# A change to a kernel

A Trainium2 kernel in Tile for eight cores. Each change is traced through the code before it is run; then its result is given, and at the end why.

## The inputs

From the reference program:

~~~python
D_MODEL = 1024
BATCH = 1
SEQ = 2048
DEPTH = 1
CTX_LEN = 256
GRID_W = 64
MIX_WIDTH = D_MODEL
CONV_WIDTH = MIX_WIDTH // 2
RG_WIDTH = MIX_WIDTH - CONV_WIDTH
CONV_K = 31
CONV_PAD = (CONV_K - 1) // 2
RG_CONV_K = 4
RG_PAD_L = RG_CONV_K // 2
RG_PAD_R = RG_CONV_K - 1 - RG_PAD_L
RG_HEADS = 8
RG_HEAD_DIM = RG_WIDTH // RG_HEADS
RG_C = 8.0
FFN_DIM = ((11 * D_MODEL // 4 + 127) // 128) * 128
FFN_CONV_K = 3
N_MOD = 6
LN_EPS = 1e-5
DEEPNORM_ALPHA = (2.0 * DEPTH) ** 0.25
DEEPNORM_BETA = (8.0 * DEPTH) ** -0.25
COL_CONV_GATE = CONV_WIDTH
COL_RG_X = 2 * CONV_WIDTH
COL_RG_GATE = 2 * CONV_WIDTH + RG_WIDTH
IN_COLS = 2 * CONV_WIDTH + 2 * RG_WIDTH
kernel_name = "hybrid_conformer_rglru_dit_trunk"
~~~

The reference program's inputs, by name, type and shape, before any split over the cores:

~~~text
x: bfloat16 [1, 2048, 1024]
c: bfloat16 [1, 1024]
ctx: bfloat16 [1, 256, 1024]
c_ctx: bfloat16 [1024]
w_ada: bfloat16 [1, 1024, 6144]
b_ada: bfloat16 [1, 6144]
w_in: bfloat16 [1, 1024, 2048]
conv_w: bfloat16 [1, 31, 512]
conv_b: bfloat16 [1, 512]
conv_ln_g: bfloat16 [1, 512]
conv_ln_b: bfloat16 [1, 512]
rg_conv_w: bfloat16 [1, 4, 512]
rg_conv_b: bfloat16 [1, 512]
rg_wa: bfloat16 [1, 2, 8, 64, 64]
rg_ba: bfloat16 [1, 2, 512]
rg_wx: bfloat16 [1, 2, 8, 64, 64]
rg_bx: bfloat16 [1, 2, 512]
rg_lambda: bfloat16 [1, 2, 512]
w_out: bfloat16 [1, 1024, 1024]
ln1_g: bfloat16 [1, 1024]
ln1_b: bfloat16 [1, 1024]
ffn_up: bfloat16 [1, 1024, 5632]
ffn_dw: bfloat16 [1, 3, 3, 5632]
ffn_dw_b: bfloat16 [1, 5632]
ffn_down: bfloat16 [1, 2816, 1024]
ln2_g: bfloat16 [1, 1024]
ln2_b: bfloat16 [1, 1024]
~~~

## The kernel

This version passes the check below.

~~~python
from concourse import bass, mybir
from concourse.masks import make_identity
BF = mybir.dt.bfloat16
F32 = mybir.dt.float32
A = mybir.ActivationFunctionType
O = mybir.AluOpType
E = mybir.EngineType
G = [list(range(8))]
ALPHA = 2.0 ** 0.25
EPS = 1e-5
DBG = None
def input_shard_spec():
    s8 = ("core_a", "core_b", "hbm")
    return {
        "x": (None, s8, None),
        "ctx": (None, s8, None),
        "conv_w": (None, None, s8),
        "conv_b": (None, s8),
        "rg_conv_w": (None, None, s8),
        "rg_conv_b": (None, s8),
        "rg_wa": (None, None, s8, None, None),
        "rg_ba": (None, None, s8),
        "rg_wx": (None, None, s8, None, None),
        "rg_bx": (None, None, s8),
        "rg_lambda": (None, None, s8),
    }
def kernel(tc, ins, outs):
    nc = tc.nc
    with tc.manual_schedule(engines={E.PE, E.Activation, E.DVE, E.Pool}):
        body(tc, nc, ins, outs[0])
def body(tc, nc, ins, out):
    def dbg(name, ap):
        if DBG is None:
            return
        d = nc.dram_tensor(name, list(ap.shape), ap.dtype)
        nc.sync.dma_start(out=d[tuple(slice(None) for _ in ap.shape)], in_=ap)
        DBG.append(name)
    def xchg(dst, items):
        with tc.collective(replica_groups=G, shared_outs=[dst], sems=1) as cc:
            (r,) = cc.sems
            tot = 0
            for o, i, form, pat, sizes in items:
                tot += cc.remote_dma_broadcast_einops(o, i, remote_sem=r, sizes=sizes, **{form: pat})
            cc.wait_inc(r, tot, acquire=[dst])
    def a2a(dst, o, i):
        xchg(dst, [(o, i, "rearrange", "R p S c -> S p R c", None)])
    def gather(dst, o, i):
        xchg(dst, [(o, i, "repeat", "R p f -> S p R f", None)])
    pid = nc.sync.partition_id()
    mm = nc.tensor.matmul
    with (
        tc.sbuf_pool(name="const", bufs=1) as cp,
        tc.psum_pool(name="psum", bufs=1) as pp,
    ):
        def bank(i, dt=F32, shape=None):
            return pp.tile(shape or [128, 512], dt, name=f"pb{i}", tag=f"pb{i}")
        def hold(ap):
            nc.vector.memset(ap, 0.0)
        ident = cp.tile([128, 128], BF, name="ident")
        make_identity(nc, ident[:])
        eps = cp.tile([128, 1], F32, name="eps")
        nc.vector.memset(eps[:], EPS)
        ones_bd = cp.tile([128, 128], BF, name="ones_bd")
        nc.vector.memset(ones_bd[:], 0.0)
        nc.vector.memset(ones_bd[0:64, 0:64], 1.0 / 512)
        nc.vector.memset(ones_bd[64:128, 64:128], 1.0 / 512)
        id64 = cp.tile([128, 64], BF, name="id64")
        nc.vector.tensor_tensor(id64[:], ident[:, 0:64], ident[:, 64:128], O.add)
        id32 = cp.tile([128, 32], BF, name="id32")
        nc.vector.tensor_tensor(id32[:], id64[:, 0:32], id64[:, 32:64], O.add)
        WU = cp.tile([128, 8, 704], BF, name="WU")
        DW = cp.tile([128, 6, 9, 32], BF, name="DW")
        DWB = cp.tile([128, 4, 6], F32, name="DWB")
        P3c = cp.tile([128, 32], F32, name="P3c")
        A2 = cp.tile([128, 8, 4], F32, name="A2")
        A2f = A2[:].rearrange("p r b -> p (r b)")
        LT = cp.tile([128, 2, 1024], BF, name="LT")
        LTd = cp.tile([128, 2, 512], BF, name="LTd")
        h2s = cp.tile([128, 2, 8, 128], BF, name="h2s")
        xr1 = cp.tile([128, 2, 1024], BF, name="xr1")
        A2b = cp.tile([128, 32], BF, name="A2b")
        junk = cp.tile([128, 1], F32, name="junk")
        def warm(func):
            nc.scalar.activation(junk[:], eps[:], func)
        with tc.sbuf_pool(name="mix", bufs=1) as mp:
            cin = mp.tile([128, 2, 8], BF, name="cin")
            nc.scalar.dma_start(out=cin[:, 0, :], in_=ins["c"][0, :].rearrange("(p j) -> p j", j=8))
            nc.scalar.dma_start(out=cin[:, 1, :], in_=ins["c_ctx"][:].rearrange("(p j) -> p j", j=8))
            wada_src = ins["w_ada"][0].rearrange("(p j) n -> p j n", j=8)
            wadaA = mp.tile([128, 8, 256], BF, name="wadaA")
            nc.sync.dma_start(out=wadaA[:], in_=wada_src[:, :, bass.ds(pid * 256, 256)])
            PbA = mp.tile([2, 128], BF, name="PbA")
            nc.sync.dma_start(
                out=PbA[:], in_=ins["b_ada"][:, bass.ds(pid * 256, 256)].rearrange("o (m n) -> (o m) n", m=2)
            )
            x_sb = mp.tile([128, 2, 1024], BF, name="x_sb", tag="x_sb")
            for h in range(2):
                nc.scalar.dma_start(
                    out=x_sb[64 * h : 64 * h + 64, :, :],
                    in_=ins["x"][0, 128 * h : 128 * h + 128, :].rearrange("(q t) d -> t q d", q=2),
                )
            ctx_sb = mp.tile([32, 1024], BF, name="ctx_sb")
            nc.scalar.dma_start(out=ctx_sb[:], in_=ins["ctx"][0])
            warm(A.Silu)
            win = [mp.tile([128, 8, 512], BF, name=f"win{i}", tag=f"win{i}") for i in range(4)]
            win_src = ins["w_in"][0].rearrange("(k p) n -> p k n", p=128)
            def load_win(i, n):
                c0 = 256 * n
                nc.sync.dma_start(
                    out=win[i][:, :, c0 : c0 + 256], in_=win_src[:, :, 512 * i + c0 : 512 * i + c0 + 256]
                )
            load_win(2, 0)
            P1 = mp.tile([40, 128], BF, name="P1")
            P1d = P1[:].rearrange("r (q c) -> r q c", q=2)
            nc.gpsimd.dma_start(out=P1d[31:35], in_=ins["rg_conv_w"][0].unsqueeze(1).to_broadcast([4, 2, 64]))
            nc.gpsimd.dma_start(out=P1d[36:37], in_=ins["rg_conv_b"][:].unsqueeze(1).to_broadcast([1, 2, 64]))
            nc.gpsimd.dma_start(out=P1d[37:38], in_=ins["rg_ba"][:])
            nc.gpsimd.dma_start(out=P1d[38:39], in_=ins["rg_bx"][:])
            nc.gpsimd.dma_start(out=P1d[39:40], in_=ins["rg_lambda"][:])
            nc.gpsimd.dma_start(out=P1d[35:36], in_=ins["conv_b"][:].unsqueeze(1).to_broadcast([1, 2, 64]))
            nc.gpsimd.dma_start(out=P1d[0:31], in_=ins["conv_w"][0].unsqueeze(1).to_broadcast([31, 2, 64]))
            XL = mp.tile([128, 2056], BF, name="XL")
            XC = mp.tile([128, 264], BF, name="XC")
            nc.gpsimd.memset(XL[:, 0:2], 0.0)
            nc.gpsimd.memset(XL[:, 2048:2056], 0.0)
            nc.gpsimd.memset(XC[:, 0:2], 0.0)
            nc.gpsimd.memset(XC[:, 256:264], 0.0)
            U = mp.tile([128, 8, 158], BF, name="U")
            nc.gpsimd.memset(U[0:64, 0, 0:15], 0.0)
            nc.gpsimd.memset(U[64:128, 7, 143:158], 0.0)
            WA = mp.tile([128, 2, 128], BF, name="WA")
            nc.vector.memset(WA[:], 0.0)
            WAc = mp.tile([128, 2, 64], BF, name="WAc")
            wadaB = mp.tile([128, 8, 512], BF, name="wadaB")
            P3 = mp.tile([32, 128], BF, name="P3")
            P3a = mp.tile([4, 128], BF, name="P3a")
            P2 = mp.tile([9, 2, 352], BF, name="P2")
            PB = mp.tile([6, 128], BF, name="PB")
            nc.gpsimd.memset(PB[:], 0.0)
            def load_wadaB():
                hold(wadaB[:, 0, 0:512:256])
                for n in range(2):
                    c0 = 256 * n
                    nc.sync.dma_start(
                        out=wadaB[:, :, c0 : c0 + 256], in_=wada_src[:, :, bass.ds(2048 + c0 + pid * 512, 256)]
                    )
                nc.sync.dma_start(
                    out=P3a[:],
                    in_=ins["b_ada"][:, bass.ds(2048 + pid * 512, 512)].rearrange("o (m n) -> (o m) n", m=4),
                )
            def load_params():
                hold(P3[0:8, 0:2])
                for i, nm in enumerate(["ln1_g", "ln1_b"]):
                    nc.sync.dma_start(out=P3[8 * i : 8 * i + 8, :], in_=ins[nm][0, :].rearrange("(k p) -> k p", p=128))
                for i, nm in enumerate(["conv_ln_g", "conv_ln_b"]):
                    nc.sync.dma_start(
                        out=P3[16 + 8 * i : 24 + 8 * i, :].rearrange("r (q c) -> r q c", q=2),
                        in_=ins[nm][0, :].rearrange("(r c) -> r c", c=64).unsqueeze(1).to_broadcast([8, 2, 64]),
                    )
                nc.sync.dma_start(
                    out=P2[:],
                    in_=ins["ffn_dw"][0].rearrange("a b (g c) -> (a b) g c", g=2)[:, :, bass.ds(pid * 352, 352)],
                )
                for g in range(2):
                    b_src = ins["ffn_dw_b"]
                    nc.sync.dma_start(
                        out=PB[3 * g : 3 * g + 2, :],
                        in_=b_src[0, bass.ds(2816 * g + pid * 352, 256)].rearrange("(i c) -> i c", c=128),
                    )
                    nc.sync.dma_start(
                        out=PB[3 * g + 2 : 3 * g + 3, 0:96], in_=b_src[:, bass.ds(2816 * g + 256 + pid * 352, 96)]
                    )
            wo_src = ins["w_out"][0].rearrange("(r p) d -> p r d", p=64)
            WO = {}
            def load_wo(i, t):
                WO[i] = mp.tile([128, 4, 1024], BF, name=f"WO{i}", tag=t)
                hold(WO[i][:, 0, 0:2])
                for q in range(2):
                    nc.sync.dma_start(out=WO[i][64 * q : 64 * q + 64], in_=wo_src[:, 4 * i : 4 * i + 4, :])
            up_src = ins["ffn_up"][0].rearrange("(k p) (g n) -> p k g n", p=128, g=2)
            def load_late():
                hold(WU[:, 0, 0:704:64])
                for g in range(2):
                    for c0, n, d0 in ((0, 256, 256 * g), (256, 64, 512 + 64 * g), (320, 32, 640 + 32 * g)):
                        nc.sync.dma_start(out=WU[:, :, d0 : d0 + n], in_=up_src[:, :, g, bass.ds(pid * 352 + c0, n)])
                hold(LT[:, :, 0])
                for i, nm in enumerate(["ln1_g", "ln1_b"]):
                    nc.sync.dma_start(out=LT[:, i, :], in_=ins[nm][:, :].to_broadcast([128, 1024]))
            cc16 = mp.tile([128, 2, 8], BF, name="cc16")
            nc.scalar.activation(cc16[:], cin[:], A.Silu)
            ptb = bank(3, BF, [128, 1024])
            nc.tensor.transpose(ptb[:, 0:2], PbA[:], ident[0:2, 0:2])
            bA = mp.tile([128, 2], F32, name="bA")
            nc.vector.tensor_copy(bA[:], ptb[:, 0:2])
            a1p = bank(4)
            for m in range(2):
                for j in range(8):
                    mm(
                        a1p[:, 2 * m : 2 * m + 2],
                        lhsT=wadaA[:, j, 128 * m : 128 * m + 128],
                        rhs=cc16[:, :, j],
                        start=j == 0,
                        stop=j == 7,
                    )
            a1 = mp.tile([128, 4], F32, name="a1")
            for m in range(2):
                nc.vector.tensor_scalar(a1[:, 2 * m : 2 * m + 2], a1p[:, 2 * m : 2 * m + 2], bA[:, m : m + 1], None, O.add)
            A1 = mp.tile([128, 8, 4], F32, name="A1")
            gather(A1[:], A1[:], a1[:])
            hold(win[2][:, 0, 256:258])
            load_win(2, 1)
            hold(WAc[:, :, 0])
            for g, nm in enumerate(["rg_wa", "rg_wx"]):
                nc.sync.dma_start(out=WAc[:, g, :], in_=ins[nm][0, :, 0].rearrange("d i j -> (d i) j"))
            for i in (1, 0):
                hold(win[i][:, 0, 0:512:256])
                for n in range(2):
                    load_win(i, n)
            A1f = A1[:].rearrange("p r (b c) -> p (r b) c", b=2)
            warm(A.Softplus)
            xT = mp.tile([128, 8, 2, 128], BF, name="xT")
            ctxT = mp.tile([128, 8, 32], BF, name="ctxT")
            for q in range(2):
                tp = bank(q, BF, [128, 8, 128])
                for k in range(8):
                    nc.tensor.transpose(tp[:, k, :], x_sb[:, q, 128 * k : 128 * k + 128], ident[:])
                for h in range(2):
                    nc.vector.tensor_copy(xT[:, :, h, 64 * q : 64 * q + 64], tp[:, :, 64 * h : 64 * h + 64])
            tpc = bank(2, BF, [128, 8, 128])
            for k in range(8):
                nc.tensor.transpose(tpc[:, k, 0:32], ctx_sb[:, 128 * k : 128 * k + 128], ident[0:32, 0:32])
            nc.vector.tensor_copy(ctxT[:], tpc[:, :, 0:32])
            hT = mp.tile([128, 8, 2, 144], BF, name="hT")
            nc.vector.tensor_scalar(A1f[:, 8:16, :], A1f[:, 8:16, :], 1.0, None, O.add)
            for k in range(8):
                o, i = hT[:, k, :, 0:128], xT[:, k]
                if k % 3 == 2:
                    nc.scalar.activation(o, i, A.Identity, scale=A1f[:, 8 + k, 0:1], bias=A1f[:, k, 0:1])
                else:
                    nc.vector.tensor_scalar(o, i, A1f[:, 8 + k, 0:1], A1f[:, k, 0:1], O.mult, O.add)
            ctm = mp.tile([128, 8, 32], BF, name="ctm")
            nc.gpsimd.tensor_tensor(ctm[:], ctxT[:], A1f[:, 8:16, 1:2].to_broadcast([128, 8, 32]), O.mult)
            for h in range(2):
                nc.gpsimd.tensor_tensor(
                    hT[:, :, h, 128:144],
                    ctm[:, :, 16 * h : 16 * h + 16],
                    A1f[:, 0:8, 1:2].to_broadcast([128, 8, 16]),
                    O.add,
                )
            for n in range(4):
                mm(bank(6 + n % 2)[:], lhsT=ident[:], rhs=x_sb[:, 0, 0:512], start=True, stop=True)
            rx = mp.tile([128, 8, 144], BF, name="rx")
            for g, (s0, n) in enumerate(((0, 3), (3, 3), (6, 2))):
                ps = bank(g)
                pv = ps[:, 0:432].rearrange("p (s c) -> p s c", s=3)
                for s in range(n):
                    w0 = 64 * (s0 + s)
                    for k in range(8):
                        for h in range(2):
                            mm(
                                pv[64 * h : 64 * h + 64, s, :],
                                lhsT=win[2][:, k, w0 : w0 + 64],
                                rhs=hT[:, k, h, :],
                                start=k == 0,
                                stop=k == 7,
                            )
                nc.scalar.copy(rx[:, s0 : s0 + n, :], pv[:, 0:n, :])
            pat = "R (h p) S c -> S p R h c"
            with tc.collective(replica_groups=G, shared_outs=[XL[:], XC[:]], sems=1) as cc:
                (r,) = cc.sems
                tot = 0
                for o in range(2):
                    for t, n, c0, cn in ((XC, 256, 128, 16), (XL, 2048, 0, 128)):
                        tot += cc.remote_dma_broadcast_einops(
                            t[64 * o : 64 * o + 64, 2 - o : n + 2 - o].rearrange("p (R h c) -> p R h c", R=8, h=2),
                            rx[:, :, c0 : c0 + cn],
                            remote_sem=r,
                            rearrange=pat,
                            sizes={"h": 2},
                        )
                cc.wait_inc(r, tot, acquire=[XL[:], XC[:]])
            pt1 = bank(5, BF, [128, 1024])
            nc.tensor.transpose(pt1[:, 0:40], P1[:], ident[0:40, 0:40])
            P1c = mp.tile([128, 40], F32, name="P1c")
            nc.vector.tensor_copy(P1c[:], pt1[:, 0:40])
            CW = mp.tile([128, 2, 64], BF, name="CW")
            for p in range(2):
                for o in range(2):
                    sl = slice(64 * o, 64 * o + 64)
                    c = 31 + 2 * p + o
                    nc.vector.tensor_scalar(CW[sl, p, :], id64[sl, :], P1c[sl, c : c + 1], None, O.mult)
            sp = mp.tile([128, 4], F32, name="sp")
            nc.scalar.activation(sp[:, 0:1], P1c[:, 39:40], A.Softplus, scale=-1.0)
            warm(A.Tanh)
            nc.vector.tensor_scalar(sp[:, 1:2], sp[:, 0:1], -4.0, None, O.mult)
            nc.vector.tensor_scalar(sp[:, 2:3], sp[:, 0:1], 4.0, None, O.mult)
            hb2 = mp.tile([128, 2], F32, name="hb2")
            nc.vector.tensor_scalar(hb2[:], P1c[:, 37:39], 0.5, None, O.mult)
            for d in range(2):
                sl = slice(64 * d, 64 * d + 64)
                nc.vector.tensor_copy(WA[sl, :, sl], WAc[sl])
            ax = mp.tile([128, 2, 1024], BF, name="ax")
            nc.vector.tensor_scalar(ax[:], x_sb[:], ALPHA, None, O.mult)
            CD = mp.tile([128, 31, 64], BF, name="CD")
            nc.vector.scalar_tensor_tensor(
                CD[:],
                id64[:].unsqueeze(1).to_broadcast([128, 31, 64]),
                0.5,
                P1c[:, 0:31].unsqueeze(2).to_broadcast([128, 31, 64]),
                O.mult,
                O.mult,
            )
            us = mp.tile([128, 8, 128], BF, name="us")
            tg = mp.tile([128, 8, 128], BF, name="tg")
            def proj_h(w, half, b, mid=None):
                ps = bank(b).rearrange("p (s c) -> p s c", s=4)
                for s in range(4):
                    if s == 2 and mid is not None:
                        mid()
                    w0 = 64 * (4 * half + s)
                    for k in range(8):
                        for h in range(2):
                            mm(
                                ps[64 * h : 64 * h + 64, s, :],
                                lhsT=win[w][:, k, w0 : w0 + 64],
                                rhs=hT[:, k, h, 0:128],
                                start=k == 0,
                                stop=k == 7,
                            )
                return ps
            def cg(half):
                ps = proj_h(1, half, 3 + half)
                nc.scalar.activation(tg[:, 4 * half : 4 * half + 4, :], ps, A.Tanh, scale=0.5)
            def cv(half, mid):
                ps = proj_h(0, half, 5 + half, mid)
                sl = slice(4 * half, 4 * half + 4)
                nc.vector.scalar_tensor_tensor(us[:, sl, :], tg[:, sl, :], 1.0, ps, O.add, O.mult)
            pgate = {}
            def gate_mm(half):
                pg = bank(5 + half).rearrange("p (s c) -> p s c", s=4)
                for s in range(4):
                    w0 = 64 * (4 * half + s)
                    for k in range(8):
                        for q in range(2):
                            mm(
                                pg[64 * q : 64 * q + 64, s, :],
                                lhsT=win[3][:, k, w0 : w0 + 64],
                                rhs=hT[:, k, :, 64 * q : 64 * q + 64],
                                start=k == 0,
                                stop=k == 7,
                            )
                pgate[half] = pg
            L = 2304
            xr = mp.tile([128, L], BF, name="xr")
            ta = mp.tile([128, L], F32, name="ta")
            av = mp.tile([128, L], F32, name="av")
            u1 = mp.tile([128, L], BF, name="u1")
            hs = mp.tile([128, L], BF, name="hs")
            chunks = [(0, 256)] + [(256 + 512 * c, 512) for c in range(4)]
            A2s, TI = {}, {}
            def rg_conv(c):
                c0, n = chunks[c]
                src, t0, T = (XC, 0, 256) if c0 == 0 else (XL, c0 - 256, 2048)
                pc = bank((0, 1, 0, 1, 0)[c])
                for p in range(2):
                    f = src[:, t0 + 2 * p : t0 + 2 * p + n]
                    e = T - t0 + 2 * p
                    b = src[:, e - n : e][:, ::-1]
                    mm(pc[0:64, 0:n], lhsT=CW[:, p, :], rhs=f, start=p == 0, stop=p == 1)
                    mm(pc[64:128, 0:n], lhsT=CW[:, p, :], rhs=b, start=p == 0, stop=p == 1)
                sl = slice(c0, c0 + n)
                nc.vector.tensor_scalar(xr[:, sl], pc[:, 0:n], P1c[:, 36:37], None, O.add)
            def rg_gates(c):
                c0, n = chunks[c]
                sl = slice(c0, c0 + n)
                pa = bank((2, 3, 2, 0, 2)[c])
                px = bank((7, 4, 7, 1, 7)[c])
                mm(pa[:, 0:n], lhsT=WA[:, 0, :], rhs=xr[:, sl], start=True, stop=True)
                mm(px[:, 0:n], lhsT=WA[:, 1, :], rhs=xr[:, sl], start=True, stop=True)
                nc.scalar.activation(ta[:, sl], pa[:, 0:n], A.Tanh, scale=0.5, bias=hb2[:, 0:1])
                ti = TI[c] = mp.tile([128, 512], BF, name="ti", bufs=3)
                nc.scalar.activation(ti[:, 0:n], px[:, 0:n], A.Tanh, scale=0.5, bias=hb2[:, 1:2])
                nc.scalar.activation(av[:, sl], ta[:, sl], A.Exp, scale=sp[:, 1:2], bias=sp[:, 1:2])
                a2 = A2s[c] = mp.tile([128, 512], F32, name="a2", bufs=2)
                nc.gpsimd.tensor_tensor(a2[:, 0:n], av[:, sl], av[:, sl], O.mult)
                nc.scalar.activation(ta[:, sl], ta[:, sl], A.Tanh, scale=sp[:, 2:3], bias=sp[:, 2:3])
            def rg_u(c):
                c0, n = chunks[c]
                sl = slice(c0, c0 + n)
                nc.vector.scalar_tensor_tensor(u1[:, sl], TI[c][:, 0:n], 1.0, xr[:, sl], O.add, O.mult)
                nc.vector.scalar_tensor_tensor(ta[:, sl], A2s[c][:, 0:n], 1.0, ta[:, sl], O.add, O.mult)
            def rg_scan(c):
                c0, n = chunks[c]
                sl = slice(c0, c0 + n)
                sq = mp.tile([128, 512], BF, name="sq", bufs=5)
                nc.scalar.activation(sq[:, 0:n], ta[:, sl], A.Sqrt, scale=0.25)
                e = nc.vector if c < 2 else nc.gpsimd
                e.tensor_tensor(u1[:, sl], u1[:, sl], sq[:, 0:n], O.mult)
                init = 0.0 if c0 == 0 else hs[:, c0 - 1 : c0]
                nc.vector.tensor_tensor_scan(hs[:, sl], av[:, sl], u1[:, sl], init, O.mult, O.add)
            cps = []
            def conv_taps(k0, k1):
                if not cps:
                    cps.extend([bank(3), bank(4)])
                for k in range(k0, k1):
                    for h in range(2):
                        for q in range(2):
                            mm(
                                cps[h][64 * q : 64 * q + 64, :],
                                lhsT=CD[64 * h : 64 * h + 64, k, :],
                                rhs=U[64 * h : 64 * h + 64, :, 64 * q + k : 64 * q + k + 64],
                                start=k == 0,
                                stop=k == 30,
                            )
            def ada2():
                pb = bank(4, BF, [128, 1024])
                nc.tensor.transpose(pb[:, 32:36], P3a[:], ident[0:4, 0:4])
                a2p = bank(6)
                for m in range(4):
                    for j in range(8):
                        mm(
                            a2p[:, m : m + 1],
                            lhsT=wadaB[:, j, 128 * m : 128 * m + 128],
                            rhs=cc16[:, 0:1, j],
                            start=j == 0,
                            stop=j == 7,
                        )
                P3b = mp.tile([128, 4], F32, name="P3b")
                nc.vector.tensor_copy(P3b[:], pb[:, 32:36])
                a2c = mp.tile([128, 4], F32, name="a2c")
                nc.vector.tensor_tensor(a2c[:], a2p[:, 0:4], P3b[:], O.add)
                gather(A2[:], A2[:], a2c[:])
            G1r = mp.tile([128, 1024], BF, name="G1r")
            G2r = cp.tile([128, 1024], BF, name="G2r")
            def bcast_row(o, c0, bs):
                for e in range(2):
                    pg = bank(bs[e])
                    for k in range(4):
                        c = c0 + 4 * e + k
                        mm(
                            pg[:, 128 * k : 128 * k + 128],
                            lhsT=A2b[:, c : c + 1].to_broadcast([128, 128]),
                            rhs=ident[:],
                            start=True,
                            stop=True,
                        )
                    nc.vector.tensor_copy(o[:, 512 * e : 512 * e + 512], pg[:])
            def fold(e, i, j):
                e.tensor_tensor(WO[i][:, j], WO[i][:, j], G1r[:], O.mult)
            DWc = cp.tile([128, 6, 10], F32, name="DWc")
            DWn = mp.tile([128, 6], F32, name="DWn")
            def dw_params():
                P2x = mp.tile([9, 2, 128], BF, name="P2x")
                nc.vector.tensor_copy(P2x[:, 0, :].rearrange("p (g c) -> p g c", g=2), P2[:, :, 256:320])
                for o in range(2):
                    nc.vector.tensor_copy(
                        P2x[:, 1, 64 * o : 64 * o + 64].rearrange("p (g c) -> p g c", g=2), P2[:, :, 320:352]
                    )
                pb = bank(7, BF, [128, 1024])
                blocks = [P2[:, 0, 0:128], P2[:, 0, 128:256], P2[:, 1, 0:128], P2[:, 1, 128:256], P2x[:, 0, :], P2x[:, 1, :]]
                for b in range(6):
                    nc.tensor.transpose(pb[:, 10 * b : 10 * b + 9], blocks[b], ident[0:9, 0:9])
                nc.tensor.transpose(pb[:, 64:70], PB[:], ident[0:6, 0:6])
                nc.tensor.transpose(pb[:, 96:128], P3[:], ident[0:32, 0:32])
                nc.vector.tensor_copy(DWc[:, :, 0:9], pb[:, 0:60].rearrange("p (b r) -> p b r", r=10)[:, :, 0:9])
                nc.vector.tensor_copy(DWn[:], pb[:, 64:70])
                nc.vector.tensor_copy(P3c[:], pb[:, 96:128])
            def u_halo():
                nc.vector.tensor_copy(U[64:128, :, 0:15], U[0:64, :, 128:143])
                nc.vector.tensor_copy(U[0:64, :, 143:158], U[64:128, :, 15:30])
                nc.vector.tensor_copy(U[0:64, 1:8, 0:15], U[64:128, 0:7, 128:143])
                nc.vector.tensor_copy(U[64:128, 0:7, 143:158], U[0:64, 1:8, 15:30])
            cg(0)
            cg(1)
            rg_conv(0)
            load_wadaB()
            hold(win[3][:, 0, 0:2])
            load_win(3, 0)
            rg_conv(1)
            rg_gates(0)
            cv(0, lambda: (rg_gates(1), rg_u(0)))
            rg_conv(2)
            cv(1, lambda: (rg_u(1), rg_gates(2)))
            a2a(U[:], U[:, :, 15:143], us[:])
            rg_conv(3)
            gate_mm(0)
            rg_gates(3)
            rg_u(2)
            rg_conv(4)
            ada2()
            rg_u(3)
            rg_gates(4)
            u_halo()
            hold(win[3][:, 0, 256:258])
            load_win(3, 1)
            load_params()
            load_wo(2, "win2")
            load_wo(3, "win1")
            load_wo(0, "win0")
            conv_taps(0, 8)
            nc.vector.tensor_copy(A2b[:], A2f)
            bcast_row(G1r[:], 0, (0, 1))
            rg_u(4)
            conv_taps(8, 16)
            gate_mm(1)
            for j in range(4):
                fold(nc.vector, 2, j)
            conv_taps(16, 31)
            warm(A.Sqrt)
            for c in range(5):
                rg_scan(c)
            yv = mp.tile([128, 8, 2, 64], BF, name="yv")
            nc.scalar.activation(
                yv[:, :, 0, :], cps[0][:].rearrange("p (s t) -> p s t", s=8), A.Identity, bias=P1c[:, 35:36]
            )
            nc.vector.tensor_scalar(
                yv[:, :, 1, :], cps[1][:].rearrange("p (s t) -> p s t", s=8), P1c[:, 35:36], None, O.add
            )
            YC = mp.tile([128, 8, 128], BF, name="YC")
            a2a(YC[:], YC[:], yv[:].rearrange("p s h t -> p s (h t)"))
            load_wo(1, "win3")
            for j in range(2):
                fold(nc.gpsimd, 3, j)
            bcast_row(G2r[:], 24, (2, 7))
            dw_params()
            warm(A.Gelu_apprx_tanh)
            gate = mp.tile([128, 8, 128], BF, name="gate")
            for half in range(2):
                sl = slice(4 * half, 4 * half + 4)
                nc.scalar.activation(gate[:, sl, :], pgate[half], A.Gelu_apprx_tanh)
            ysq = mp.tile([128, 8, 128], BF, name="ysq")
            hsum = mp.tile([128, 8, 128], BF, name="hsum")
            fw = hs[:, 256:L].rearrange("p (b sh q t) -> p b sh q t", b=2, sh=8, q=2)
            bw = hs[:, 256:L][:, ::-1].rearrange("p (b sh q t) -> p b sh q t", b=2, sh=8, q=2)
            for b in range(2):
                ph = bank(b)
                for q in range(2):
                    mm(ph[64 * q : 64 * q + 64, :], lhsT=ident[:, 0:64], rhs=fw[:, b, :, q, :], start=True, stop=False)
                for q in range(2):
                    mm(ph[64 * q : 64 * q + 64, :], lhsT=ident[:, 64:128], rhs=bw[:, b, :, q, :], start=False, stop=True)
                nc.scalar.copy(hsum[:, 4 * b : 4 * b + 4, :], ph[:].rearrange("p (s c) -> p s c", s=4))
            YH = mp.tile([128, 8, 128], BF, name="YH")
            a2a(YH[:], YH[:], hsum[:])
            warm(A.Sqrt)
            for j in range(2, 4):
                fold(nc.gpsimd, 3, j)
            for j in range(4):
                fold(nc.vector, 0, j)
            nc.vector.tensor_tensor(ysq[:], YC[:], YC[:], O.mult)
            st = bank(2)
            for r in range(8):
                mm(st[:, 0:128], lhsT=ones_bd[:], rhs=YC[:, r, :], start=r == 0, stop=r == 7)
            st2 = bank(7)
            for j in range(2):
                fold(nc.vector, 1, j)
            for r in range(8):
                mm(st2[:, 0:128], lhsT=ones_bd[:], rhs=ysq[:, r, :], start=r == 0, stop=r == 7)
            yrg = mp.tile([128, 8, 128], BF, name="yrg")
            for half in range(2):
                sl = slice(4 * half, 4 * half + 4)
                nc.vector.tensor_tensor(yrg[:, sl], YH[:, sl], gate[:, sl], O.mult)
            t1p = [[bank(0), bank(1)], [bank(3), bank(4)]]
            for q in range(2):
                for dh in range(2):
                    mm(
                        t1p[q][dh][:],
                        lhsT=ident[:],
                        rhs=ax[:, q, 512 * dh : 512 * dh + 512],
                        start=True,
                        stop=False,
                        skip_group_check=True,
                    )
            def w_out(r, last=False):
                y = yrg if r >= 8 else ycv
                for dh in range(2):
                    for q in range(2):
                        mm(
                            t1p[q][dh][:],
                            lhsT=y[64 * q : 64 * q + 64, r % 8, :],
                            rhs=WO[r // 4][64 * q : 64 * q + 64, r % 4, 512 * dh : 512 * dh + 512],
                            start=False,
                            stop=last,
                            skip_group_check=True,
                        )
            for r in range(8, 16):
                w_out(r)
            m2 = mp.tile([128, 128], F32, name="m2")
            nc.scalar.activation(m2[:], st[:, 0:128], A.Square)
            var = mp.tile([128, 128], F32, name="var")
            nc.vector.scalar_tensor_tensor(var[:], m2[:], -1.0, st2[:, 0:128], O.mult, O.add)
            nc.scalar.activation(var[:], var[:], A.Sqrt, bias=eps[:])
            warm(A.Silu)
            rsb = mp.tile([128, 128], BF, name="rsb")
            with nc.allow_low_precision(reason="the factor multiplies a bf16 operand"):
                nc.vector.reciprocal(rsb[:], var[:])
            nm = mp.tile([128, 128], BF, name="nm")
            nc.vector.scalar_tensor_tensor(nm[:], st[:, 0:128], -1.0, rsb[:], O.mult, O.mult)
            yn = mp.tile([128, 8, 128], BF, name="yn")
            ycv = mp.tile([128, 8, 128], BF, name="ycv")
            for r0 in range(0, 8, 2):
                sl = slice(r0, r0 + 2)
                nc.vector.tensor_tensor(yn[:, sl], YC[:, sl], rsb[:].unsqueeze(1).to_broadcast([128, 2, 128]), O.mult)
                nc.vector.tensor_tensor(yn[:, sl], yn[:, sl], nm[:].unsqueeze(1).to_broadcast([128, 2, 128]), O.add)
            for r in range(8):
                nc.scalar.activation(
                    ycv[:, r, :], yn[:, r, :], A.Silu, scale=P3c[:, 16 + r : 17 + r], bias=P3c[:, 24 + r : 25 + r]
                )
            warm(A.Sqrt)
            for j in range(2, 4):
                fold(nc.vector, 1, j)
            dbg("ycv", ycv[:])
            dbg("yrg", yrg[:])
            hg = cp.tile([128, 8], F32, name="hg")
            hb = cp.tile([128, 8], F32, name="hb")
            nc.vector.scalar_tensor_tensor(hg[:], A2f[:, 16:24], 1.0, P3c[:, 0:8], O.add, O.mult)
            nc.vector.scalar_tensor_tensor(hb[:], A2f[:, 16:24], 1.0, P3c[:, 8:16], O.add, O.mult)
            nc.vector.tensor_tensor(hb[:], hb[:], A2f[:, 8:16], O.add)
            load_late()
            for sg in range(4):
                for i in range(4):
                    p = 32 * ((i + sg) % 4)
                    nc.gpsimd.tensor_copy(DWB[p : p + 32, sg, :], DWn[32 * i : 32 * i + 32, :])
            for r in range(8):
                w_out(r, r == 7)
            bst = cp.tile([128, 2, 2, 6], F32, name="bst")
            mv = cp.tile([128, 2, 2], F32, name="mv")
            sd = cp.tile([128, 2, 3], F32, name="sd")
            xh = cp.tile([128, 2, 1024], BF, name="xh")
            def stats(q):
                for dh in range(2):
                    nc.vector.bn_stats(bst[:, q, dh, :], t1p[q][dh][:])
                nc.vector.bn_aggr(mv[:, q, :], bst[:, q])
                nc.scalar.activation(sd[:, q, 0:1], mv[:, q, 1:2], A.Sqrt, bias=eps[:])
            def inv(q):
                nc.vector.reciprocal(sd[:, q, 1:2], sd[:, q, 0:1])
                nc.vector.scalar_tensor_tensor(sd[:, q, 2:3], mv[:, q, 0:1], -1.0, sd[:, q, 1:2], O.mult, O.mult)
            def norm(q):
                nc.scalar.activation(xh[:, q, 512:1024], t1p[q][1][:], A.Identity, scale=sd[:, q, 1:2], bias=sd[:, q, 2:3])
                nc.vector.tensor_scalar(xh[:, q, 0:512], t1p[q][0][:], sd[:, q, 1:2], sd[:, q, 2:3], O.mult, O.add)
            def h2_out(q):
                tp = [bank((2, 6)[q] + d, BF, [128, 4, 128]) for d in ((0, 3) if q == 0 else (0, 1))]
                for k in range(8):
                    nc.tensor.transpose(tp[k // 4][:, k % 4, :], xh[:, q, 128 * k : 128 * k + 128], ident[:])
                for k in range(8):
                    o, i = h2s[:, q, k, :], tp[k // 4][:, k % 4, :]
                    if k >= 4:
                        nc.scalar.activation(o, i, A.Identity, scale=hg[:, k : k + 1], bias=hb[:, k : k + 1])
                    else:
                        nc.vector.tensor_scalar(o, i, hg[:, k : k + 1], hb[:, k : k + 1], O.mult, O.add)
            stats(0)
            inv(0)
            norm(0)
            h2_out(0)
            stats(1)
            inv(1)
            norm(1)
            h2_out(1)
        with tc.sbuf_pool(name="ffn", bufs=1) as fp:
            HH = [fp.tile([128, 8, 512], BF, name="H2", tag="H2", bufs=4) for _ in range(4)]
            order = (0, 2, 1, 3)
            H2 = {}
            def h2_gather(n):
                i = order[n]
                v = HH[n][:].rearrange("p R (k c) -> p R k c", k=8)
                H2[i] = v
                xchg(v, [(v, h2s[:, i % 2, :, 64 * (i // 2) : 64 * (i // 2) + 64], "repeat", "R p k t -> S p R k t", None)])
            h2_gather(0)
            z = [fp.tile([128, 34, 66], BF, name=f"z{b}") for b in range(5)]
            zs = fp.tile([128, 18, 66], BF, name="zs")
            for t in z:
                nc.gpsimd.memset(t[:, 0, :], 0.0)
                nc.gpsimd.memset(t[:, 33, :], 0.0)
                nc.gpsimd.memset(t[:, :, 0:1], 0.0)
                nc.gpsimd.memset(t[:, :, 65:66], 0.0)
            nc.gpsimd.memset(zs[:], 0.0)
            for n in range(1, 4):
                h2_gather(n)
            for b in range(6):
                nc.gpsimd.tensor_tensor(
                    DW[:, b],
                    id32[:].unsqueeze(1).to_broadcast([128, 9, 32]),
                    DWc[:, b, 0:9].unsqueeze(2).to_broadcast([128, 9, 32]),
                    O.mult,
                )
            nc.vector.tensor_scalar(LT[:], LT[:], ALPHA, None, O.mult)
            for q in range(2):
                nc.gpsimd.tensor_tensor(xr1[:, q], xh[:, q], LT[:, 0, :], O.mult)
                nc.gpsimd.tensor_tensor(xr1[:, q], xr1[:, q], LT[:, 1, :], O.add)
            XR = fp.tile([128, 4, 512], BF, name="XR")
            for h in range(2):
                for e in range(2):
                    nc.sync.dma_start(
                        out=XR[64 * e : 64 * e + 64, 2 * h : 2 * h + 2],
                        in_=xr1[64 * h : 64 * h + 64, :, 512 * e : 512 * e + 512],
                    )
            act = [fp.tile([128, 8, 256], BF, name=f"act{b}") for b in range(3)]
            actR = [fp.tile([128, 8, 256], BF, name=f"actR{b}") for b in range(3)]
            WD = fp.tile([128, 3, 8, 1024], BF, name="WD")
            zero = fp.tile([128, 32], BF, name="zero")
            nc.gpsimd.memset(zero[:], 0.0)
            for n in range(8):
                mm(bank(3 + n % 2)[:], lhsT=ident[:], rhs=xh[:, 0, 0:512], start=True, stop=True)
            cnt = [0]
            def evac(o, i):
                cnt[0] += 1
                if cnt[0] % 2:
                    nc.scalar.copy(o, i)
                else:
                    nc.vector.tensor_copy(o, i)
            for n, i in enumerate(order):
                for b in range(5):
                    ps = bank((6 * n + b) % 8)
                    for k in range(8):
                        mm(
                            ps[:],
                            lhsT=WU[:, k, 128 * b : 128 * b + 128],
                            rhs=H2[i][:, :, k, :],
                            start=k == 0,
                            stop=k == 7,
                        )
                    evac(z[b][:, 1 + i : 33 : 4, 1:65], ps[:].rearrange("p (R t) -> p R t", R=8))
                ps = bank((6 * n + 5) % 8)
                for k in range(8):
                    for rg in range(2):
                        mm(
                            ps[64 * rg : 64 * rg + 64, 0:256],
                            lhsT=WU[:, k, 640:704],
                            rhs=H2[i][:, 4 * rg : 4 * rg + 4, k, :],
                            start=k == 0,
                            stop=k == 7,
                        )
                evac(zs[:, 1 + i : 17 : 4, 1:65], ps[:, 0:256].rearrange("p (R t) -> p R t", R=4))
                if n == 0:
                    hold(LTd[:, :, 0])
                    for i, nm in enumerate(["ln2_g", "ln2_b"]):
                        for e in range(2):
                            nc.sync.dma_start(
                                out=LTd[64 * e : 64 * e + 64, i],
                                in_=ins[nm][:, 512 * e : 512 * e + 512].to_broadcast([64, 512]),
                            )
                if n == 1:
                    hold(WD[:, :, :, 0])
                    wd_src = ins["ffn_down"][0].rearrange("(R q) d -> q R d", R=8)
                    for b in range(3):
                        for p in range(4):
                            i = (p + 3 * (pid // 2)) % 4
                            if b == 2:
                                i = i % 3
                            nc.sync.dma_start(
                                out=WD[32 * p : 32 * p + 32, b], in_=wd_src[bass.ds(128 * b + i * 32, 32)]
                            )
                if n == 3:
                    nc.vector.tensor_copy(zs[0:64, 17, 1:65], zs[64:128, 1, 1:65])
                    nc.vector.tensor_copy(zs[64:128, 0, 1:65], zs[0:64, 16, 1:65])
                if n >= 2:
                    for x in range(12 * (n - 2), 12 * (n - 1)):
                        e = nc.vector if x % 3 == 0 else nc.gpsimd
                        e.tensor_tensor(WD[:, x // 8, x % 8], WD[:, x // 8, x % 8], G2r[:], O.mult)
            def tile_mm(ps, sg, i, zt, zg, db, tap, r0):
                dy, dx = divmod(tap, 3)
                p, q = 32 * ((i + sg) % 4), 32 * zg
                mm(
                    ps[sg][p : p + 32, :],
                    lhsT=DW[q : q + 32, db, tap, :],
                    rhs=zt[q : q + 32, r0 + dy : r0 + dy + 8, dx : dx + 64],
                    start=tap == 0,
                    stop=tap == 8,
                )
            def conv_block(b, b0):
                ps = [bank(b0 + i) for i in range(4)]
                for tap in range(9):
                    for sg in range(4):
                        for i in range(4):
                            tile_mm(ps, sg, i, z[b], i, b, tap, 8 * sg)
                return ps
            def conv_rest(gate, b0):
                ps = [bank(b0 + i) for i in range(4)]
                for sg in range(4):
                    p = 32 * ((3 + sg) % 4)
                    mm(ps[sg][p : p + 32, :], lhsT=zero[p : p + 32, :], rhs=z[4][p : p + 32, 0:8, 0:64], start=True, stop=True)
                for tap in range(9):
                    for sg in range(4):
                        for i in range(2):
                            tile_mm(ps, sg, i, z[4], 2 * gate + i, 4, tap, 8 * sg)
                    for sg in range(4):
                        tile_mm(ps, sg, 2, zs, 2 * (sg // 2) + gate, 5, tap, 8 * (sg % 2))
                return ps
            def gelu(pg, b, sg):
                ge = fp.tile([128, 512], BF, name="ge", bufs=6)
                nc.scalar.activation(ge[:], pg[sg][:], A.Gelu_apprx_tanh, bias=DWB[:, sg, 3 + b : 4 + b])
                return ge
            def gmul(pu, b, sg, ge):
                nc.vector.scalar_tensor_tensor(
                    act[b][:, 2 * sg : 2 * sg + 2, :].rearrange("p c t -> p (c t)"),
                    pu[sg][:],
                    DWB[:, sg, b : b + 1],
                    ge[:],
                    O.add,
                    O.mult,
                )
            warm(A.Gelu_apprx_tanh)
            for b in range(3):
                pg = conv_block(2 + b, 0) if b < 2 else conv_rest(1, 0)
                ges = [gelu(pg, b, i) for i in range(4)]
                pu = conv_block(b, 4) if b < 2 else conv_rest(0, 4)
                for i in range(4):
                    gmul(pu, b, i, ges[i])
                a2a(actR[b][:], actR[b][:], act[b][:])
            warm(A.Sqrt)
            dn = {}
            def down(i, b, first=False, last=False):
                if first:
                    dn[i] = bank(i)
                    mm(dn[i][:], lhsT=ident[:], rhs=XR[:, i], start=True, stop=False, skip_group_check=True)
                for r in range(8):
                    for e in range(2):
                        mm(
                            dn[i][64 * e : 64 * e + 64, :],
                            lhsT=actR[b][:, r, 64 * i : 64 * i + 64],
                            rhs=WD[:, b, r, 512 * e : 512 * e + 512],
                            start=False,
                            stop=last and r == 7,
                            skip_group_check=True,
                        )
            ov = out[0].rearrange("(R i t) (e f) -> i e t R f", i=4, t=64, e=2)
            def finish(i, t):
                bs = fp.tile([128, 6], F32, name="bs", bufs=2)
                v2 = fp.tile([128, 8], F32, name="v2", bufs=2)
                nc.vector.bn_stats(bs[:], t)
                nc.vector.bn_aggr(v2[:, 0:2], bs[:])
                nc.vector.tensor_scalar(v2[:, 2:4], v2[:, 0:2], 0.5, None, O.mult)
                nc.vector.scalar_tensor_tensor(v2[:, 3:4], v2[:, 0:1], v2[:, 2:3], v2[:, 3:4], O.mult, O.add)
                nc.vector.tensor_copy(v2[0:64, 4:6], v2[64:128, 2:4])
                nc.vector.tensor_copy(v2[64:128, 4:6], v2[0:64, 2:4])
                nc.vector.tensor_tensor(v2[:, 4:6], v2[:, 4:6], v2[:, 2:4], O.add)
                nc.vector.scalar_tensor_tensor(v2[:, 5:6], v2[:, 4:5], v2[:, 4:5], v2[:, 5:6], O.mult, O.subtract)
                nc.scalar.activation(v2[:, 6:7], v2[:, 5:6], A.Sqrt, bias=eps[:], scale=-1.0)
                fs = fp.tile([128, 512], BF, name="fs", bufs=2)
                ft = fp.tile([128, 512], F32, name="ft", bufs=2)
                nc.vector.tensor_scalar(v2[:, 7:8], v2[:, 4:5], -1.0, None, O.mult)
                nc.vector.scalar_tensor_tensor(ft[:], t, v2[:, 7:8], LTd[:, 0], O.add, O.mult)
                nc.vector.reciprocal(v2[:, 6:7], v2[:, 6:7])
                nc.vector.scalar_tensor_tensor(fs[:], ft[:], v2[:, 6:7], LTd[:, 1], O.mult, O.add)
                FN = fp.tile([128, 8, 512], BF, name="FN", tag="H2", bufs=4)
                gather(FN[:], FN[:], fs[:])
                for e in range(2):
                    nc.sync.dma_start(out=ov[i, e], in_=FN[64 * e : 64 * e + 64])
            for i in range(2):
                down(i, 0, first=True)
                down(i, 1)
            for i in range(2):
                down(i, 2, last=True)
                finish(i, dn[i][:])
            for i in range(2, 4):
                down(i, 0, first=True)
                down(i, 1)
                down(i, 2, last=True)
                finish(i, dn[i][:])
~~~

## The check

Each version is built for the chip and then run in the instruction-level simulator with its race detector on. The run must end, and the outputs must be finite and agree with the reference within bounds. A version can fail by a data race, a semaphore race, a deadlock, NaN or inf, wrong values, a read of memory that it has not written, or a refusal by the build. The simulator fills memory that was never written with NaN and refuses most reads of bytes that still belong to an earlier tile. Tile gives a tile its slot at its first write; tiles of one tag take their slots in the order in which the code first writes them, while other ready work may be reordered; a deadlock over slots is found when the kernel is built.

## Change 1, to the kernel above

~~~diff
--- before.py
+++ after.py
@@ -82,6 +82,9 @@
         junk = cp.tile([128, 1], F32, name="junk")
         def warm(func):
             nc.scalar.activation(junk[:], eps[:], func)
+        def heat(n, bs):
+            for i in range(n):
+                mm(bank(bs[i % 2])[:], lhsT=ident[:], rhs=h2s[:, 0, 0:4, :], start=True, stop=True)
         with tc.sbuf_pool(name="mix", bufs=1) as mp:
             cin = mp.tile([128, 2, 8], BF, name="cin")
             nc.scalar.dma_start(out=cin[:, 0, :], in_=ins["c"][0, :].rearrange("(p j) -> p j", j=8))
@@ -247,7 +250,7 @@
                     A1f[:, 0:8, 1:2].to_broadcast([128, 8, 16]),
                     O.add,
                 )
-            for n in range(4):
+            for n in range(5):
                 mm(bank(6 + n % 2)[:], lhsT=ident[:], rhs=x_sb[:, 0, 0:512], start=True, stop=True)
             rx = mp.tile([128, 8, 144], BF, name="rx")
             for g, (s0, n) in enumerate(((0, 3), (3, 3), (6, 2))):
@@ -483,13 +486,9 @@
             cv(1, lambda: (rg_u(1), rg_gates(2)))
             a2a(U[:], U[:, :, 15:143], us[:])
             rg_conv(3)
+            rg_u(2)
             gate_mm(0)
             rg_gates(3)
-            rg_u(2)
-            rg_conv(4)
-            ada2()
-            rg_u(3)
-            rg_gates(4)
             u_halo()
             hold(win[3][:, 0, 256:258])
             load_win(3, 1)
@@ -497,32 +496,31 @@
             load_wo(2, "win2")
             load_wo(3, "win1")
             load_wo(0, "win0")
-            conv_taps(0, 8)
+            rg_conv(4)
+            conv_taps(0, 1)
+            rg_gates(4)
+            conv_taps(1, 4)
+            rg_u(3)
+            ada2()
+            rg_u(4)
+            conv_taps(4, 16)
             nc.vector.tensor_copy(A2b[:], A2f)
             bcast_row(G1r[:], 0, (0, 1))
-            rg_u(4)
-            conv_taps(8, 16)
             gate_mm(1)
-            for j in range(4):
-                fold(nc.vector, 2, j)
             conv_taps(16, 31)
             warm(A.Sqrt)
             for c in range(5):
                 rg_scan(c)
             yv = mp.tile([128, 8, 2, 64], BF, name="yv")
-            nc.scalar.activation(
-                yv[:, :, 0, :], cps[0][:].rearrange("p (s t) -> p s t", s=8), A.Identity, bias=P1c[:, 35:36]
-            )
-            nc.vector.tensor_scalar(
-                yv[:, :, 1, :], cps[1][:].rearrange("p (s t) -> p s t", s=8), P1c[:, 35:36], None, O.add
-            )
+            for h in range(2):
+                nc.scalar.activation(
+                    yv[:, :, h, :], cps[h][:].rearrange("p (s t) -> p s t", s=8), A.Identity, bias=P1c[:, 35:36]
+                )
             YC = mp.tile([128, 8, 128], BF, name="YC")
             a2a(YC[:], YC[:], yv[:].rearrange("p s h t -> p s (h t)"))
             load_wo(1, "win3")
             for j in range(2):
                 fold(nc.gpsimd, 3, j)
-            bcast_row(G2r[:], 24, (2, 7))
-            dw_params()
             warm(A.Gelu_apprx_tanh)
             gate = mp.tile([128, 8, 128], BF, name="gate")
             for half in range(2):
@@ -545,14 +543,15 @@
             for j in range(2, 4):
                 fold(nc.gpsimd, 3, j)
             for j in range(4):
-                fold(nc.vector, 0, j)
+                fold(nc.vector, 2, j)
             nc.vector.tensor_tensor(ysq[:], YC[:], YC[:], O.mult)
+            dw_params()
             st = bank(2)
             for r in range(8):
                 mm(st[:, 0:128], lhsT=ones_bd[:], rhs=YC[:, r, :], start=r == 0, stop=r == 7)
             st2 = bank(7)
             for j in range(2):
-                fold(nc.vector, 1, j)
+                fold(nc.vector, 0, j)
             for r in range(8):
                 mm(st2[:, 0:128], lhsT=ones_bd[:], rhs=ysq[:, r, :], start=r == 0, stop=r == 7)
             yrg = mp.tile([128, 8, 128], BF, name="yrg")
@@ -586,6 +585,8 @@
                 w_out(r)
             m2 = mp.tile([128, 128], F32, name="m2")
             nc.scalar.activation(m2[:], st[:, 0:128], A.Square)
+            for j in range(2, 4):
+                fold(nc.vector, 0, j)
             var = mp.tile([128, 128], F32, name="var")
             nc.vector.scalar_tensor_tensor(var[:], m2[:], -1.0, st2[:, 0:128], O.mult, O.add)
             nc.scalar.activation(var[:], var[:], A.Sqrt, bias=eps[:])
@@ -606,7 +607,7 @@
                     ycv[:, r, :], yn[:, r, :], A.Silu, scale=P3c[:, 16 + r : 17 + r], bias=P3c[:, 24 + r : 25 + r]
                 )
             warm(A.Sqrt)
-            for j in range(2, 4):
+            for j in range(4):
                 fold(nc.vector, 1, j)
             dbg("ycv", ycv[:])
             dbg("yrg", yrg[:])
@@ -652,9 +653,11 @@
             norm(0)
             h2_out(0)
             stats(1)
+            heat(8, (0, 1))
             inv(1)
             norm(1)
             h2_out(1)
+            bcast_row(G2r[:], 24, (0, 1))
         with tc.sbuf_pool(name="ffn", bufs=1) as fp:
             HH = [fp.tile([128, 8, 512], BF, name="H2", tag="H2", bufs=4) for _ in range(4)]
             order = (0, 2, 1, 3)
@@ -698,8 +701,7 @@
             WD = fp.tile([128, 3, 8, 1024], BF, name="WD")
             zero = fp.tile([128, 32], BF, name="zero")
             nc.gpsimd.memset(zero[:], 0.0)
-            for n in range(8):
-                mm(bank(3 + n % 2)[:], lhsT=ident[:], rhs=xh[:, 0, 0:512], start=True, stop=True)
+            heat(2, (3, 4))
             cnt = [0]
             def evac(o, i):
                 cnt[0] += 1
~~~

### Trace

1. The diff in order.
 - `heat(n, bs)`: a new helper; matmuls of `ident` with `h2s[:, 0, 0:4, :]` into `bank(bs[i % 2])`.
 - The early warm-up loop: 4 trips become 5, on banks 6 and 7.
 - `rg_u(2)` moves ahead of `gate_mm(0)`. `rg_conv(4)`, `rg_gates(4)`, `rg_u(3)`, `ada2()` and `rg_u(4)` move below the loads and interleave with `conv_taps(0, 1)`, `(1, 4)`, `(4, 16)`. Banks: 0, 2, 7, 3, 4, 6; tags `ti`, `a2`.
 - The folds of `WO[2]` leave this stretch; both halves of `yv` go to ScalarE.
 - `bcast_row(G2r[:], 24, (2, 7))` and `dw_params()` leave their place after the YC exchange.
 - `WO[2]` is folded after the YH exchange, `dw_params()` comes after `ysq`, and the `WO[0]` and `WO[1]` folds move.
 - `heat(8, (0, 1))` after `stats(1)`, and `bcast_row(G2r[:], 24, (0, 1))` after `h2_out(1)`.
 - The 8 warm-up matmuls in the ffn part become `heat(2, (3, 4))`.

2. `heat`. Are the bytes of `h2s[:, 0, 0:4, :]` written before the first call? `h2_out(0)` writes `h2s[:, q, k, :]` for q = 0, k = 0..7: k 0..3 on VectorE, k 4..7 on ScalarE. The call stands after `h2_out(0)`, so Tile sees the read after the write. The moving operand is bf16 [128, 4, 128], 512 columns, and the output is one fp32 bank of 2 KiB, which is the limit of one matmul by the Trainium skill's PSUM page. The operands are legal.

3. Banks of the heat calls. At `heat(8, (0, 1))`, pb0 and pb1 last held `t1p[0][0]` and `t1p[0][1]`. Their last readers are `stats(0)` and `norm(0)`, both earlier. `t1p[1]` sits on banks 3 and 4 and is untouched there. `heat(2, (3, 4))` comes after `norm(1)`, the last reader of `t1p[1]`. The heat results are never read, so each tile is released after its own matmul. The `G2r` broadcast then takes banks 0 and 1 after them; `A2b` was copied from `A2f` long before. This closes.

4. The loop of 5: trips use banks 6, 7, 6, 7, 6, each tile written once and never read. The next users are `rg_gates(0)` on 7 and `cv(1)` on 6. It closes at once.

5. Tag `a2` with `bufs=2`. Does any `rg_gates` ask for a slot whose owner has a later read? Order: gates 0, gates 1, u 0, u 1, gates 2, u 2, gates 3, gates 4, u 3, u 4. gates(2) takes a2[0]'s slot, read by u 0. gates(3) takes a2[1]'s, read by u 1. gates(4) takes a2[2]'s, whose reader `rg_u(2)` now stands before `gate_mm(0)`. Tag `ti` has 3 slots: gates(4) takes TI[1]'s, read by u 1. No slot is wanted early.

6. Banks of the moved rg calls. `rg_conv(4)` uses bank `(0, 1, 0, 1, 0)[4]` = 0, last held by pa of gates(3), read by the Tanh already traced. `rg_gates(4)` uses 2 and 7, last held by gates(2). None touches 3 or 4. `bcast_row(G1r[:], 0, (0, 1))` follows the read of `rg_conv(4)` and that of gates(3). Closed.

7. `conv_taps` and `ada2`. The first call runs `cps.extend([bank(3), bank(4)])`. With k = 0, h = 0 writes `cps[0]` (pb3) and h = 1 writes `cps[1]` (pb4), so both tiles take their slots in `conv_taps(0, 1)`. `conv_taps(1, 4)` accumulates k = 1, 2, 3. Then `ada2()` runs, and its first line is `pb = bank(4, BF, [128, 1024])`, followed by `nc.tensor.transpose(pb[:, 32:36], P3a[:], ident[0:4, 0:4])`. That is a second tile of tag pb4, in a pool opened with `bufs=1`. Is `cps[1]` finished by then?

8. It is not. Its remaining accessors are `conv_taps(4, 16)` and `conv_taps(16, 31)`, where k = 30 carries `stop`, and the ScalarE read `cps[h][:]` with h = 1 into `yv`. All stand after `ada2()`. The tile's release depends on all its accessors, so the only pb4 slot stays with `cps[1]` until the `yv` read. In the earlier order `ada2()` preceded `conv_taps(0, 8)`, and `pb` was read into `P3b` before `cps` took the bank.

9. Could another order save it? The kernel body runs under `tc.manual_schedule` with `E.PE` among its engines, so PE keeps the written order. The transpose into `pb` therefore precedes the matmuls of k = 4..30 on PE. The transpose waits for the release of `cps[1]`; that release waits for the later matmuls and the `yv` read; those matmuls wait behind the transpose. The cycle is closed. No hunk alters the body of `ada2`, so `bank(4)` stands there. `a2p = bank(6)` is harmless: pb6 last held the `cv(1)` result, which has been read.

10. A side path: could sharing the bank without a wait corrupt sums instead? The Trainium skill's PSUM page says a transpose of 2-byte elements clears the bank's written bits and overwrites, which would damage the open convolution sums. With one slot per tag, the write does not get the bank at all, so the cycle comes first.

11. Remaining places. `dw_params` on bank 7 now follows `ysq`, and `st2 = bank(7)` comes after its three copies out; `P3c` is first needed at `ycv`. Folds: `WO[2]` j 0..3 and `WO[3]` j 0..3 come before `w_out(8..15)`; `WO[0]` 0..1 and 2..3 and `WO[1]` 0..3 come before `w_out(0..7)`. Each is folded once. `yv` on ScalarE reads fp32 PSUM and writes bf16 SBUF, which is legal.

12. Weighing. The heat calls, slot tags and folds come out clean. The certain fault is the second pb4 tile first written while `cps[1]` is open, on every schedule that keeps PE order. A deadlock over slots is found when the kernel is built, so the forecast is a deadlock before any value is computed.

Verdict before the run: it deadlocks (chance of passing: 3 in 100).

### Result

The version deadlocked.

~~~text
concourse.bass_interp.DeadlockException: Deadlock detected!
Tile pb4_932 (needed by I-933, InstMatmult from kernel.py::420) is waiting for a slot of tag 'pb4' (without tag= or offset=, a tile's tag is its name) of pool 'psum' (bufs=1); all of that tag's slots are held by pb4_902.
If the tiles on a line above must be live at the same time, raise bufs= for their tag or give some of them another tag.
Core 0, ins I-935, InstMatmult from kernel.py::424 deadlocked waiting for instruction I-933, InstMatmult from kernel.py::420 to start in instruction I-935
Core 0, ins I-936, InstMatmult from kernel.py::424 deadlocked waiting for instruction I-935, InstMatmult from kernel.py::424 to start in instruction I-936
Core 0, ins I-937, InstMatmult from kernel.py::424 deadlocked waiting for instruction I-936, InstMatmult from kernel.py::424 to start in instruction I-937
Core 0, ins I-944, InstMatmult from kernel.py::424 deadlocked waiting for instruction I-943, InstMatmult from kernels/tile_own_8
~~~

## Trying a fix

Steps 7 to 9 found this. Tile pb4_932 is `pb` in `ada2`, I-933 its transpose at line 420, and pb4_902 is `cps[1]`; the line 424 matmuls queue behind. The moved `ada2()` needs a free bank: 1 is drained, and `bcast_row` takes it only afterwards.

~~~diff
--- before.py
+++ after.py
@@ -417,5 +417,5 @@
                             )
             def ada2():
-                pb = bank(4, BF, [128, 1024])
+                pb = bank(1, BF, [128, 1024])
                 nc.tensor.transpose(pb[:, 32:36], P3a[:], ident[0:4, 0:4])
                 a2p = bank(6)
~~~

Bank 1 last held `px` of `rg_gates(3)`, whose Tanh is traced before `ada2()`. `pb` is read into `P3b` before `bcast_row(G1r[:], 0, (0, 1))` asks for that bank, so no slot waits on later work. The tile still fills 2 KiB. Banks 3 and 4 stay with `cps` until `yv`; the other moved calls use 0, 2, 6 and 7. The remaining risk is a fault elsewhere that the build stop hid; a recount of banks, tags and folds finds none. Chance of passing: 90 in 100.

The patched version passed the check.

The run confirms that moving `pb` off bank 4 frees the build and that no second fault appears under the checker; the patched version was not run on a chip. The patch cures the fault and keeps the change. The second half of `bcast_row(G1r[:], 0, (0, 1))` now also waits for its slot until the copy into `P3b`, which it already followed through `a2c`, `A2` and `A2b`. "the other moved calls use 0, 2, 6 and 7" is false: the moved `G2r` broadcast also uses bank 1, much later.

## Why change 1 failed

One slot per tag, kept until the tile's last accessor: the rule comes from `bufs=1` in the code and from the message. PE under `tc.manual_schedule` keeps its written order, so the accessors of the open tile cannot pass the transpose that waits for the slot.

Before the change, `ada2()` stood ahead of `conv_taps(0, 8)`, and `pb` was read into `P3b` before `cps` took bank 4.

On a chip. The build stops while the instructions are being ordered, so no program exists and nothing reaches a chip.

The trace in hindsight. The forecast was right, and steps 7 to 9 decided it. One detail of step 1 is false: `rg_u(4)` already stood below the loads, after `bcast_row(G1r[:], 0, (0, 1))`, and the change moves it up, ahead of `conv_taps(4, 16)`. The forecast does not rest on it, and the order in step 5 is right. Recounted: gates(4) takes a2[2]'s slot and TI[1]'s, `rg_conv(4)` takes bank 0, `rg_gates(4)` banks 2 and 7, and the five warm-up trips use banks 6, 7, 6, 7, 6.

Step 10's side path, bits cleared in an open accumulation, is not run, since the build stops earlier. The doubts closed in steps 2 to 6 and 11 are not tested by this failure, but the patched version passed with only the bank of `pb` altered, which supports them under the checker.

To carry over. When a call is moved into the middle of an accumulation, list the PSUM tags it opens and compare them with the tags of the open accumulators. With `bufs=1` and a fixed PE order, a shared tag is a deadlock when the new tile's first write is on PE and the open tile still has later matmuls on PE behind it.
